# A change to a kernel

A Trainium2 kernel in Tile. Each change is traced through the code before it is run; then its result is given, and at the end why.

## The inputs

From the reference program:

~~~python
D_MODEL = 1024
BATCH = 1
SEQ = 512
DEPTH = 2
HEAD_DIM = 128
ROT_DIM = HEAD_DIM // 4
ROPE_THETA = 500000.0
DIL_PAIRS = ((128, 1), (512, 4), (2048, 16))
N_GROUPS = len(DIL_PAIRS)
A_HEADS = D_MODEL // HEAD_DIM
A_WIDTH = A_HEADS * HEAD_DIM
A_QKV = N_GROUPS * A_WIDTH
B_HEADS = D_MODEL // HEAD_DIM
B_KEY = 128
B_VAL = 128
B_WIDTH = B_HEADS * B_VAL
CHUNK = 64
MEM_LEN = 256
MEM_HEADS = 4
MEM_WIDTH = MEM_HEADS * HEAD_DIM
MIX_WIDTH = A_WIDTH + MEM_WIDTH
IN_A = 3 * A_QKV + MEM_WIDTH + MIX_WIDTH
IN_B = 3 * B_HEADS * B_KEY + MEM_WIDTH + MIX_WIDTH
N_A_LAYERS = (DEPTH + 1) // 2
N_B_LAYERS = DEPTH // 2
EPS = 1e-6
ATTN_SCALE = 1.0 / math.sqrt(HEAD_DIM)
GRID_W = 64
CTX_LEN = 256
HEAD_DIM_2 = 64
ROPE_BASE = 10000.0
NORM_EPS = 1e-6
NEG_INF = -1e30
Q_BLOCK = 128
DIFF_HEADS = 4
DIFF_WIDTH = DIFF_HEADS * 2 * HEAD_DIM_2
NA_HEADS = 8
NA_WIDTH = NA_HEADS * HEAD_DIM_2
NA_MAX_ROWS = 8
NA_COLS = 16
AB_Q_COLS = DIFF_WIDTH + NA_WIDTH
GQA_HEADS = 16
def setup_inputs(seed=0):
    out = dict(first_inputs(seed))
    for name, value in second_inputs(seed + 1).items():
        if name != "x":
            out[name + "_2"] = value
    return out
def setup_inputs(seed=0):
    import zlib
    import numpy as np
    out = dict(_drawn_inputs(seed))
    spreads = {}
    factors = {'q_gain_a': 8.0,
     'k_gain_a': 8.0,
     'mem_norm_gain': 8.0,
     'mem_q_gain': 8.0,
     'mem_k_gain': 8.0,
     'norm_g_2': 8.0,
     'diff_lambda_2': 23.491,
     'diff_sub_g_2': 31.535,
     'na_rpb_2': 8.0,
     'attn_sinks_2': 8.0,
     'final_g_2': 32.052}
    for name, (base, spread) in spreads.items():
        noise = np.random.default_rng([zlib.crc32(name.encode()), seed]).standard_normal(out[name].shape)
        drawn = base * np.exp(spread * noise) if base else spread * noise
        out[name] = jnp.asarray(drawn.astype(out[name].dtype))
    for name, factor in factors.items():
        out[name] = (out[name] * factor).astype(out[name].dtype)
    return out
~~~

## The kernel

This version passes the check below. Parts that the changes do not touch are left out, as marked.

~~~python
import heapq
import math
from contextlib import ExitStack
import numpy as np
import concourse.bass as bass
import concourse.tile as tile
from concourse import mybir
F32 = mybir.dt.float32
F32R = mybir.dt.float32r
I32 = mybir.dt.int32
U8 = mybir.dt.uint8
AF = mybir.ActivationFunctionType
ALU = mybir.AluOpType
AX = mybir.AxisListType
PSUM = bass.MemoryType.PSUM
DRAM = bass.MemoryType.DRAM
D = 1024
S = 512
NT = 4
KC = 8
EPS = 1e-6
NEG = -1e30
def _constants():
    p = np.arange(128)
    c = {}
    c["ident"] = np.eye(128)
    j = np.arange(256)
    dist = 128 + p[:, None] - j[None, :]
    c["mask0"] = np.where((dist >= 0) & (dist <= 128), 0.0, NEG)
    dd = p[:, None] - p[None, :]
    c["mask1"] = np.where(dd >= 0, 0.0, NEG)
    c["mask2"] = np.where((dd >= 0) & (dd % 4 == 0), 0.0, NEG)
    c["invf"] = np.tile((500000.0 ** (-np.arange(0, 32, 2, dtype=np.float32) / np.float32(32))).astype(np.float32), (128, 1))
    c["tri"] = (p[:, None] <= p[None, :]) * 1.0
    c["sfx"] = (p[:, None] > p[None, :]) * 1.0
    d = np.arange(128)
    rot = np.zeros((128, 128))
    lo = d[d % 32 < 16]
    rot[lo + 16, lo] = -1.0
    rot[lo, lo + 16] = 1.0
    c["rot"] = rot
    cols, off, parts = {}, 0, []
    for k, v in c.items():
        cols[k] = (off, v.shape[1])
        off += v.shape[1]
        parts.append(v.astype(np.float32))
    return np.concatenate(parts, axis=1), cols
CST, CCOL = _constants()
LEVELS = (64, 32, 16, 8, 4, 2, 1)
def _axial():
    t = np.arange(S)
    inv = np.float32(10000.0) ** (-np.arange(16, dtype=np.float32) / np.float32(16))
    ar = (t // 64).astype(np.float32)[:, None] * inv
    ac = (t % 64).astype(np.float32)[:, None] * inv
    ang = np.concatenate([ar, ar, ac, ac], axis=-1).astype(np.float32)
    cs = np.stack([np.cos(ang).T, np.sin(ang).T], axis=1).astype(np.float32)
    return np.ascontiguousarray(np.concatenate([cs, cs], axis=0)).reshape(128, 2 * S)
AXIAL = _axial()
BLO = (0, 0, 1, 2)
BHI = (2, 3, 4, 4)
BOFF = (0, 256, 640, 1024)
def _swa_mask():
    i = np.arange(128)[:, None]
    j = np.arange(384)[None, :]
    return np.where(np.abs(i - (j - 128)) <= 128, 0.0, NEG).astype(np.float32)
def _na_index():
    q = np.arange(128)
    out = []
    for i in (0, 1, 3):
        qc, qr = 16 * i + q // 8, q % 8
        k = np.arange(BLO[i] * 128, BHI[i] * 128)
        kc, kr = k // 8, k % 8
        st = np.clip(qc - 8, 0, 48)
        ok = (kc[None, :] >= st[:, None]) & (kc[None, :] < st[:, None] + 16)
        dr = kr[None, :] - qr[:, None] + 7
        dc = np.clip(kc[None, :] - qc[:, None] + 15, 0, 30)
        out.append(np.where(ok, dr * 31 + dc, 465))
    return np.concatenate(out, axis=1)
NA_INDEX = _na_index()
NA_OFF = (0, 256, 256, 640)
FPARTS = ((0, 6), (6, 12), (12, 18), (18, 22))
def _level_masks():
    s = np.arange(128)[:, None]
    t = np.arange(128)[None, :]
    m = [((s // (2 * b) == t // (2 * b)) & (s % (2 * b) < b))[:, np.arange(128) % (2 * b) >= b] for b in LEVELS] + [s == t]
    return np.concatenate(m, axis=1).astype(np.float32)
LMASK = _level_masks()
MANUAL = False
AHEAD = 2
WBUFS = (3, 3)
# ... lines 91 to 97 stand in the diff
    kp = 1024 // n
    return np.ascontiguousarray(w[:, cols].reshape(k // 128 // kp, kp, 128, n).transpose(0, 2, 1, 3)).reshape(-1, 128, 1024)
def _chunks(w, *cols):
    return np.concatenate([_pieces(w, np.asarray(c)) for c in cols])
KORD = (8, 9, 10, 11, 0, 1, 2, 3, 4, 5, 6, 7)
def layout(inp):
    f = {k: np.asarray(v) for k, v in inp.items()}
    a = np.arange
    cat = np.concatenate
    o = {}
    o["cst"] = CST
    o["lmask"] = LMASK
    o["x"] = f["x"][0]
    o["mem"] = f["mem"][0]
    pos = f["positions"][0]
    o["pos"] = np.ascontiguousarray(cat([pos.reshape(4, 128).T, pos.reshape(128, 4)], axis=1))
    col = lambda g: g.reshape(-1, 8, 128).transpose(2, 0, 1)
    o["gcols"] = np.ascontiguousarray(cat([col(f["norm_gain"]), col(f["mem_norm_gain"]), col(f["norm_g_2"])], axis=1))
    wa = f["w_in_a"][0]
    cols = [a(9216, 9728)]
    for b in range(4):
        h = b * 256 + a(256)
        for g in range(3):
            cols.append(cat([g * 1024 + h, 3072 + g * 1024 + h]))
        cols.append(cat([6144 + 1024 + h, 6144 + 2048 + h]))
        cols.append(6144 + h)
    cols += [9728 + 1024 + a(512), 9728 + a(512), 9728 + 512 + a(512)]
    o["wA"] = _chunks(wa, *cols)
    rows = cat([k * 128 + a(128) for k in KORD])
    o["wOA"] = _chunks(f["w_out_a"][0][rows], a(512), 512 + a(512))
    o["wMKV"] = cat([_chunks(f["w_mem_kv"][l], a(512), 512 + a(512)) for l in range(2)])
    qk = np.stack([f["q_gain_a"][0], f["k_gain_a"][0]], axis=0)
    o["gA_row"] = np.ascontiguousarray(qk[:, :, 0:32]).reshape(1, 192)
    o["gA_col"] = np.ascontiguousarray(qk.reshape(6, 128).T)
    o["gM_col"] = np.ascontiguousarray(np.stack([f["mem_q_gain"], f["mem_k_gain"]], axis=1).reshape(4, 128).T)
    wb = f["w_in_b"][0]
    cols = []
    for b in range(4):
        h = b * 256 + a(256)
        cols += [cat([1024 + h, 2048 + h]), h]
    cols += [3072 + a(512), 3584 + 1024 + a(512), 3584 + a(512), 3584 + 512 + a(512)]
    o["wB"] = _chunks(wb, *cols)
    o["wOB"] = _chunks(f["w_out_b"][0][rows], a(512), 512 + a(512))
    o["lbl"] = np.ascontiguousarray(f["lb_logits"].reshape(2, 4, 256).transpose(1, 0, 2)).reshape(4, 512)
    o["gB_col"] = np.ascontiguousarray(f["o_gain_b"][0].reshape(128, 1))
    aw = f["ada_w_2"]
    o["wADA"] = np.ascontiguousarray(aw.reshape(2, 8, 128, 6, 1024).transpose(0, 3, 1, 2, 4)).reshape(96, 128, 1024)
    ab = f["ada_b_2"].reshape(2, 6, 4, 256)
    abp = np.zeros((2, 6, 4, 32, 256), np.float32)
    abp[:, :, :, 0:2] = ab[:, :, :, None]
    o["bADA"] = abp.reshape(12, 128, 256)
    cc = np.stack([f["c_2"][0], f["c_ctx_2"]], axis=0)
    o["cc"] = np.ascontiguousarray(cc.reshape(2, 8, 128).transpose(2, 1, 0)).reshape(128, 16)
    o["ctx"] = f["ctx_2"][0]
    o["axial"] = AXIAL
    o["swa"] = _swa_mask()
    o["final_g"] = f["final_g_2"].reshape(1, 1024)
    o["lam"] = f["diff_lambda_2"].reshape(1, 256)
    o["gS_col"] = np.ascontiguousarray(f["diff_sub_g_2"].reshape(128, 1))
    o["sinks"] = f["attn_sinks_2"].reshape(1, 16)
    rpb = f["na_rpb_2"][0].reshape(8, 465)
    rpb = cat([rpb, np.full((8, 1), NEG, np.float32)], axis=1)
    o["nab"] = np.ascontiguousarray(rpb[:, NA_INDEX])
    wab = f["w_in_ab_2"][0]
    cols = []
    for q0, k0, v0 in ((512, 2048, 2560), (0, 1024, 1536)):
        cols.append(v0 + a(512))
        for h in range(4):
            cols.append(cat([c + h * 128 + a(128) for c in (q0, k0)]))
    o["wAB"] = _chunks(wab, *cols)
    o["wOAB"] = _chunks(f["w_out_ab_2"][0].reshape(8, 128, 1024)[list(KORD2)].reshape(1024, 1024), a(512), 512 + a(512))
    row = []
    for gp in range(2):
        for hq in range(4):
            for g in (2 * gp, 2 * gp + 1):
                row.append((4 * g + hq) * 64 + a(64))
    row = cat(row)
    o["wC"] = _chunks(f["w_in_c_2"][0], 1024 + a(512), *row.reshape(8, 128))
    o["wOC"] = _chunks(f["w_out_c_2"][0][row], a(512), 512 + a(512))
    for l in range(2):
# ... lines 178 to 180 left out
        o[f"wG{l}"] = cat([_pieces(w2[p0 * 128:p1 * 128], ch * 512 + a(512)) for p0, p1 in FPARTS for ch in range(2)])
# ... lines 182 to 188 left out
class Builder:
# ... lines 190 to 207 left out
    def poll(self):
        go = True
        while go:
            go = False
            for w in list(self.waits):
                if w[0]():
                    self.waits.remove(w)
# ... lines 215 to 253 left out
    def mm3(self, out, sh, sl, mh, ml, start, stop):
        self.mm(out, sh, mh, start, False)
        self.mm(out, sh, ml, False, False)
        self.mm(out, sl, mh, False, stop)
# ... lines 258 to 327 left out
    def act(self, get, kc, p):
        self.until(lambda: get() is not None and kc in get().lo)
        return (get().hi if p == 0 else get().lo)[kc]
    def tok(self, get, t, done, c0=0, w=512, ncols=512, stat=None):
        stat = stat or self.nat
        return Bank([128, w], [(lambda pt: pt, lambda kc, kk, p, W: stat(self.act(get, kc, p), t),
                                lambda kc, kk, p, W: W[p][:, kk * ncols + c0:kk * ncols + c0 + w])], done)
    def tok2(self, get, t, done, c0=0, ncols=256):
        reg = [(lambda pt, a=a: pt[:, a], lambda kc, kk, p, W, a=a: self.nat(self.act(get, kc, p), t + a),
                lambda kc, kk, p, W: W[p][:, kk * ncols + c0:kk * ncols + c0 + 256]) for a in range(2)]
        return Bank([128, 2, 256], reg, done)
    def feat(self, get, c0, done, ncols=512):
        return Bank([128, S], [(lambda pt: pt, lambda kc, kk, p, W: W[p][:, kk * ncols + c0:kk * ncols + c0 + 128],
                                lambda kc, kk, p, W: self.act(get, kc, p))], done)
    def feat2(self, get, cs, done, ncols=256):
        reg = [(lambda pt, a=a: pt[:, a], lambda kc, kk, p, W, c=c: W[p][:, kk * ncols + c:kk * ncols + c + 128],
                lambda kc, kk, p, W: self.act(get, kc, p)) for a, c in enumerate(cs)]
# ... lines 345 to 362 left out
    def norm_new(self, nt, g, sh, where, outs):
        N = Split()
        N.nt, N.g, N.sh, N.where, N.outs = nt, g, sh, where, outs
        N.ss, N.xn, N.n = self.sm([128, nt, 2], f"nss{nt}"), {}, 0
        return N
    def norm_half(self, N, t, ch, xs):
        junk = self.s2([128, 512], name="junk")
        self.nc.scalar.activation(out=junk, in_=xs, func=AF.Square, accum_out=N.ss[:, t, ch:ch + 1])
    def norm_row(self, N, t, xh):
# ... lines 372 to 375 left out
        for ch in range(2):
            xn = self.s2([128, 512], name="xn")
            if ch == 0:
                nc.scalar.activation(out=xn, in_=xh[ch], func=AF.Copy, scale=r)
            else:
                nc.vector.tensor_scalar(out=xn, in0=xh[ch], scalar1=r, scalar2=None, op0=ALU.mult)
            N.xn[t, ch] = xn
# ... lines 383 to 427 left out
    def norm_load(self, srcs, first=False):
        nc = self.nc
        xs = []
        for t, src in enumerate(srcs):
# ... lines 432 to 435 left out
            else:
                x = [self.s2([128, 512], name="xin") for _ in range(2)]
                for ch in range(2):
                    nc.scalar.dma_start(out=x[ch], in_=src[:, ch * 512:(ch + 1) * 512])
            xs.append(x)
        return xs
    def norm_in(self, srcs, g, sh, where, xs=None):
        hT = Split()
        N = self.norm_new(len(srcs), g, sh, where, hT)
        xs = xs or self.norm_load(srcs)
        for t, x in enumerate(xs):
            for ch in range(2):
                self.norm_half(N, t, ch, x[ch])
# ... lines 449 to 470 left out
    def setup(self):
        nc = self.nc
        self.ada_i, self.mods, self.modc = 0, {}, {}
# ... lines 474 to 527 left out
    def ada_end(self, l, v, acc):
        nc = self.nc
        if v % 3 == 2:
            m = self.dram.tile([128, 256], F32, name=f"mod{l}{v}", tag=f"mod{l}{v}")
            nc.scalar.dma_start(out=m, in_=acc)
            self.mods[l, v] = m
# ... lines 534 to 544 left out
    def gate_row(self, l, r, v, ch):
        t = self.s2([128, 2, 256], name="gate")
        src = self.mods[l, v].rearrange("(j u) c -> j u c", u=32)[2 * ch:2 * ch + 2, r, :]
        self.nc.scalar.dma_start(out=t, in_=src.partition_broadcast(128))
        return t.rearrange("p a c -> p (a c)")
# ... lines 550 to 584 left out
        st = {"n": 0}
# ... lines 586 to 608 left out
        st = {}
# ... lines 610 to 686 left out
    def plan_out(self, name, norm, before):
        st = {"x": {}}
        def start(ch):
            if ch == 0:
# ... lines 691 to 698 left out
            return [self.tok(lambda: self.yT, t, lambda pt, t=t: done(ch, t, pt)) for t in range(NT)]
        def done(ch, t, pt):
            x, N = st["x"][t], st["N"]
            xs = x[:, ch * 512:(ch + 1) * 512]
            self.nc.vector.tensor_tensor(out=xs, in0=pt, in1=xs, op=ALU.add)
            if N is not None:
                self.norm_half(N, t, ch, xs)
            if ch == 1:
# ... lines 707 to 709 left out
        for ch in range(2):
            self.chunk(name, 6 * ch, 6, 2, lambda ch=ch: start(ch), hold=HOLD * ch)
# ... lines 712 to 756 left out
    def rotate(self, tk, gr, i):
        nc = self.nc
        T = self.CS[gr]
        sl = slice(2 * i, 2 * i + 2)
        ab = self.s2([128, 2, 2, 4, 32], name="rota")
        nc.gpsimd.tensor_tensor(out=ab[:, 0], in0=tk[:, :, :, 0:32], in1=T[:, 0, sl], op=ALU.mult)
        nc.gpsimd.tensor_tensor(out=ab[:, 1, :, :, 0:16], in0=tk[:, :, :, 16:32], in1=T[:, 1, sl, :, 0:16], op=ALU.mult)
        nc.gpsimd.tensor_tensor(out=ab[:, 1, :, :, 16:32], in0=tk[:, :, :, 0:16], in1=T[:, 1, sl, :, 16:32], op=ALU.mult)
        nc.gpsimd.tensor_tensor(out=tk[:, :, :, 0:32], in0=ab[:, 0], in1=ab[:, 1], op=ALU.add)
    def plan_a(self):
# ... lines 767 to 773 left out
        def later():
# ... lines 775 to 777 left out
            yield XWAIT
# ... lines 779 to 805 left out
    def plan_batch_a(self, b):
        nc = self.nc
        p0 = 4 + 18 * b
        st = {"P": {}, "V": {}, "sc": 0, "h": {}}
# ... lines 810 to 820 left out
        def qk(g):
# ... lines 822 to 831 left out
            for hh in range(2):
                qT, kT = T[hh], T[2 + hh]
                if g == 0:
                    P = self.s4([128, 4, 256], name="P0")
# ... lines 836 to 847 left out
                else:
                    if hh == 0:
                        st["PP", g] = self.s4([128, 2, 4, 128], name="P12")
                    P = st["PP", g][:, hh]
# ... lines 852 to 854 left out
                    for r in range(4):
                        sl = slice(r * 128, r * 128 + 128)
                        self.mm(ps[:, r, :], qT[:, sl], kT[:, sl], True, True)
# ... lines 858 to 886 left out
    def groups_a(self, b, st):
# ... lines 888 to 922 left out
        P = st["P"]
# ... lines 924 to 1010 left out
        st = {"f": [], "v": []}
# ... lines 1012 to 1033 left out
    def gla(self, b, st):
# ... lines 1035 to 1040 left out
        for i in range(2):
            f, sl = st["f"][i], slice(2 * i, 2 * i + 2)
            nc.scalar.activation(out=t1[:, sl], in_=f, func=AF.Abs)
            nc.vector.scalar_tensor_tensor(out=bb[:, sl], in0=f, scalar=0.0, in1=bc(lb, 2), op0=ALU.min, op1=ALU.add)
            nc.scalar.activation(out=t1[:, sl], in_=t1[:, sl], func=AF.Exp, scale=-1.0)
            nc.scalar.activation(out=t1[:, sl], in_=t1[:, sl], func=AF.Ln, bias=1.0)
            yield 1.0
        for i in range(2):
            f, sl = st["f"][i], slice(2 * i, 2 * i + 2)
            nc.vector.tensor_tensor(out=bb[:, sl], in0=bb[:, sl], in1=t1[:, sl], op=ALU.subtract)
            nc.vector.tensor_tensor(out=kk[:, sl], in0=bb[:, sl], in1=f, op=ALU.subtract)
            nc.gpsimd.tensor_tensor(out=t1[:, sl], in0=bb[:, sl], in1=bc(la, 2), op=ALU.subtract)
# ... lines 1053 to 1106 left out
        def score(n, p):
# ... lines 1108 to 1111 left out
            for h in range(2):
                for t in range(4):
                    sl = slice(t * 128, t * 128 + 128)
                    self.mm(ps[:, h, t], X[:, h, sl], w(X[:, h, sl]), True, True)
# ... lines 1116 to 1118 left out
        def diagonal():
            mk = self.lmask[:, 448:576].unsqueeze(1).to_broadcast([128, 4, 128])
            for h in range(2):
                ps = self.ps([128, 4, 128], "pA")
                for t in range(4):
                    sl = slice(t * 128, t * 128 + 128)
                    self.mm(ps[:, t, :], kT[:, h, sl], qT[:, h, sl], True, True)
# ... lines 1126 to 1256 left out
    def diff_job(self, h, U, Kc, Kx, Vc, Vx, nt, dst, end, turn=None):
# ... lines 1258 to 1262 left out
        st = {"n": 0}
        nb = 2 if Kx is None else 6
        def fin(t, P):
# ... lines 1266 to 1281 left out
        for t in range(nt):
            ts = slice(t * 128, t * 128 + 128)
            P = [(self.s4 if nb == 6 else self.s2)([128, nb * 128], name="dP") for _ in range(2)]
# ... lines 1285 to 1311 left out
            self.spawn(self.after(DWAIT, fin(t, P[0])))
# ... lines 1313 to 1323 left out
    def plain_pair(self, U, K, V, c0, dst, end):
        nc = self.nc
        for a in range(2):
            P = self.s2([128, 2, 256], name="cP")
# ... lines 1328 to 1354 left out
    def band_pair(self, U, Kc, Kx, Vc, Vx, vcol, bias, sink, dst, view, end, turn, small=False):
        nc = self.nc
        N = [(BHI[i] - BLO[i]) * 128 for i in range(4)]
# ... lines 1358 to 1362 left out
        st = {"n": 0}
        def head(a):
# ... lines 1365 to 1370 left out
            for ip in range(2):
                sl = slice(2 * ip, 2 * ip + 2)
# ... lines 1373 to 1376 left out
                nc.vector.tensor_reduce(out=m[:, 0, sl], in_=psc, op=ALU.max, axis=AX.X)
# ... lines 1378 to 1383 left out
                nc.vector.tensor_tensor(out=m[:, 0, sl], in0=m[:, 0, sl], in1=m[:, 1, sl], op=ALU.max)
                if sink is not None:
                    nc.vector.tensor_scalar(out=m[:, 0, sl], in0=m[:, 0, sl], scalar1=sink[a], scalar2=-1.0,
                                            op0=ALU.max, op1=ALU.mult)
                else:
                    nc.vector.tensor_scalar(out=m[:, 0, sl], in0=m[:, 0, sl], scalar1=-1.0, scalar2=None, op0=ALU.mult)
# ... lines 1390 to 1463 left out
        st = {"V": {}, "n": 0}
# ... lines 1465 to 1576 left out
        st = {}
# ... lines 1578 to 1598 left out
            nc.sync.dma_start(out=st["sk"], in_=self.I["sinks"][0].partition_broadcast(128))
            def donek(gp, pt):
                k = yield from self.rope(pt)
                K = st["K"][gp]
                self.stack_k(k, [(K[a][:, 0], K[a][:, 1]) for a in range(2)])
            def donev(t, pt):
                if t == 0:
                    st["Vx"] = self.s4([128, 4, 256], name="Vx")
                nc.scalar.activation(out=st["Vx"][:, t:t + 2], in_=pt, func=AF.Copy)
            return ([self.feat(lambda: self.hT, 128 * gp, lambda pt, gp=gp: self.spawn(donek(gp, pt))) for gp in range(2)] +
                    [self.tok2(lambda: self.hT, t, lambda pt, t=t: donev(t, pt), c0=256, ncols=512) for t in (0, 2)])
        def queries(p):
            gp, hq = p // 4, p % 4
            def start():
                self.until(lambda: self.att_turn >= 2 * p - 2)
                return [self.feat(lambda: self.hT, 0, lambda pt: self.spawn(doneq(pt)), ncols=128)]
            def doneq(pt):
                q = yield from self.rope(pt)
                U = self.s4([128, 2, S], F32R, name="U")
                Ul = [U[:, 0], U[:, 1]]
                self.stack_q(q, Ul, 0.125)
                yield 3.0
                K, Kc, sk = st["K"][gp], st["Kc"][gp], st["sk"]
                def bias(a, i):
                    o = 128 if i == 0 else 0
                    return st["swa"][:, o:o + (BHI[i] - BLO[i]) * 128]
                def dst():
                    self.y[p] = self.hp.tile([128, S], F32, tag=f"c{p}", name="y")
                    return self.y[p]
                hd = [4 * (2 * gp + a) + hq for a in range(2)]
                yield from self.band_pair(Ul, [(Kc[:, a, 0], Kc[:, a, 1]) for a in range(2)],
                                          [(K[a][:, 0], K[a][:, 1]) for a in range(2)], lambda j: st["Vc"][:, j],
                                          lambda j: st["Vx"][:, j], lambda a: (2 * gp + a) * 64, bias,
                                          [sk[:, d:d + 1] for d in hd], dst, lambda z: z,
                                          lambda: self.ydone.add(("x", p)), 2 * p, small=True)
            self.chunk("wC", 4 + p, 1, 8, start)
        self.call(begin)
        self.chunk("wC", 0, 4, 2, ctx_kv)
        self.chunk("wC", 0, 4, 2, x_kv)
        for p in range(8):
            queries(p)
        self.plan_out2(1)
        self.call(self.dump2("c1m"))
        if self.stop == "c1m":
            return
        self.plan_ffn(1)
        self.call(self.dump2("c1"))
    def plan_out2(self, l):
        order = KORD2 if l == 0 else range(8)
        def split():
            nc = self.nc
            for pos, kc in enumerate(order):
                yield lambda: ("x", kc) in self.ydone and (l == 1 or ("c", kc) in self.ydone)
                for S_, y, n in ((self.yT, self.y, S), (self.yTc, self.yc if l == 0 else None, 256)):
                    if y is None:
                        continue
                    hl = (self.s4 if n == S else self.s2)([128, 2, n], F32R, name="yT")
                    nc.scalar.activation(out=hl[:, 0], in_=y[kc], func=AF.Copy)
                    nc.vector.tensor_tensor(out=hl[:, 1], in0=y[kc], in1=hl[:, 0].bitcast(F32), op=ALU.subtract)
                    S_.hi[pos], S_.lo[pos] = hl[:, 0], hl[:, 1]
                yield 0.2
        def load():
            yield lambda: len(self.yT.lo) == 8
            for t in ([4, 5] if l == 0 else []) + list(range(4)):
                x = self.s4([128, D], name="x")
                self.nc.scalar.dma_start(out=x, in_=self.xd[t] if t < 4 else self.I["ctx"][(t - 4) * 128:(t - 3) * 128, :])
                self.rows[t] = x
        def begin():
            self.yT, self.yTc, self.rows = Split(), Split(), {}
            self.spawn(split())
            self.spawn(load())
        self.call(begin)
        def norm():
            self.nhT, self.nhTc = Split(), Split()
            g, s = self.modc[l, 4], self.modc[l, 3]
            N = {"x": self.norm_new(NT, g[:, 0], s[:, 0], self.x_places(), self.nhT)}
            if l == 0:
                N["c"] = self.norm_new(2, g[:, 1], s[:, 1], self.c_places(), self.nhTc)
            return N
        self.out2(f"wO{'AB' if l == 0 else 'C'}", 0, 4, l, 2, lambda: self.yT, lambda: self.yTc, norm)
# ... lines 1679 to 1689 stand in the diff
            if which != "x" and l == 0:
                bs = [self.tok(getc, t, lambda pt, t=t: done(ch, 4 + t, pt)) for t in range(2)] + bs
            return bs
        def done(ch, t, pt):
# ... lines 1694 to 1700 stand in the diff
            e = nc.vector if (ch == 1 and norm is not None) else nc.gpsimd
            e.tensor_tensor(out=xs, in0=xs, in1=tm, op=ALU.add)
            if norm is None:
                return
            N = st["N"]["x" if t < 4 else "c"]
# ... lines 1706 to 1712 stand in the diff
                        nc.scalar.dma_start(out=self.xd[t], in_=self.rows[t])
        for ch in range(2):
            for which in (("x", "c") if l == 0 and v == 2 and ch == 0 else ("xc",)):
                self.chunk(name, p0 + n * ch, n, 2, lambda ch=ch, which=which: start(ch, which),
                           hold=min(HOLD, n) if ch and norm is not None else 0)
    def final(self, N, t):
        nc = self.nc
        s = self.sm([128, 1], "nsum")
        nc.gpsimd.tensor_tensor(out=s, in0=N.ss[:, t, 0:1], in1=N.ss[:, t, 1:2], op=ALU.add)
        r = self.rstd(s, 1, D, "nrm")
        for ch in range(2):
# ... lines 1724 to 1730 stand in the diff
        def begin():
            self.hT, self.hTc = self.nhT, self.nhTc
        self.call(begin)
        def hidden(blk, st, k):
            w = {}
            def start():
                if k == 0:
                    st["u"], st["uc"] = Split(), Split()
                bs = [self.feat(lambda: self.hT, 0, done1, ncols=256), self.feat(lambda: self.hT, 128, done3, ncols=256)]
                if both:
                    bs = [self.feat2(lambda: self.hTc, (0, 128), donec)] + bs
                return bs
            def done1(pt):
                w["sg"] = self.s2([128, S], name="sg")
                nc.scalar.activation(out=w["sg"], in_=pt, func=AF.Silu)
            def split(ut, out, n):
                hl = (self.s4 if n == S else self.s2)([128, 2, n], F32R, name="u")
                nc.scalar.activation(out=hl[:, 0], in_=ut, func=AF.Copy)
                nc.vector.tensor_tensor(out=hl[:, 1], in0=ut, in1=hl[:, 0].bitcast(F32), op=ALU.subtract)
                out.hi[k], out.lo[k] = hl[:, 0], hl[:, 1]
            def done3(pt):
                ut = self.s2([128, S], name="ut")
                nc.vector.tensor_tensor(out=ut, in0=pt, in1=w["sg"], op=ALU.mult)
                split(ut, st["u"], S)
            def donec(pt):
                sg = self.s2([128, 2, 256], name="sgc")
                nc.scalar.activation(out=sg[:, 0], in_=pt[:, 0], func=AF.Silu)
                nc.vector.tensor_tensor(out=sg[:, 1], in0=pt[:, 1], in1=sg[:, 0], op=ALU.mult)
                split(sg[:, 1], st["uc"], 256)
            self.chunk(f"wF{l}", 2 * blk, 2, 4, start)
        def norm():
            if l == 0:
                self.nhT, self.nhTc = Split(), Split()
                g, s = self.modc[1, 1], self.modc[1, 0]
                self.xd = [self.dram.tile([128, D], F32, name=f"xe{t}", tag=f"xe{t}") for t in range(NT)]
                return {"x": self.norm_new(NT, g[:, 0], s[:, 0], self.x_places(), self.nhT),
                        "c": self.norm_new(2, g[:, 1], s[:, 1], self.c_places(), self.nhTc)}
            N = self.norm_new(NT, None, None, None, None)
            N.row = self.row(self.I["final_g"][0], name="FG")
            return {"x": N}
        p = 0
        for part, (b0, b1) in enumerate(FPARTS):
            st = {}
            for blk in range(b0, b1):
                hidden(blk, st, blk - b0)
            n = (b1 - b0) // 2
            last = part == len(FPARTS) - 1
            self.out2(f"wG{l}", p, n, l, 5, lambda st=st: st["u"], lambda st=st: st["uc"], norm if last else None,
                      final=last and l == 1)
            p += 2 * n
    def dump2(self, stop):
        def fn():
            if self.stop == stop:
                self.drain()
                for t in self.rows:
                    self.nc.sync.dma_start(out=self.out[t * 128:(t + 1) * 128, :], in_=self.rows[t])
        return fn
def build(tc, I, out, stop=None):
    Builder(tc, I, out, stop).run()
def kernel(**inputs):
    import concourse.bacc as bacc
    from concourse.bass_utils import run_bass_kernel_spmd
    arrays = layout(inputs)
    nc = bacc.Bacc("TRN2", target_bir_lowering=False, num_devices=1)
    aps = {k: nc.dram_tensor(f"in_{k}", v.shape, mybir.dt.from_np(v.dtype), kind="ExternalInput").ap()
           for k, v in arrays.items()}
    out = nc.dram_tensor("out_x", (S, D), F32, kind="ExternalOutput").ap()
    with tile.TileContext(nc) as tc:
        build(tc, aps, out)
    r = run_bass_kernel_spmd(nc, [{f"in_{k}": v for k, v in arrays.items()}], core_ids=[0])
    return r.results[0]["out_x"].reshape(1, S, D)
~~~

## The check

Each version is built for the chip and then run in the instruction-level simulator with its race detector on. The run must end, and the outputs must be finite and agree with the reference within bounds. A version can fail by a data race, a semaphore race, a deadlock, NaN or inf, wrong values, a read of memory that it has not written, or a refusal by the build. The simulator fills memory that was never written with NaN and refuses most reads of bytes that still belong to an earlier tile. Tile gives a tile its slot at its first write; tiles of one tag take their slots in the order in which the code first writes them, while other ready work may be reordered; a deadlock over slots is found when the kernel is built.

## Change 1, to the kernel above

~~~diff
--- before.py
+++ after.py
@@ -91,7 +91,7 @@
 HOLD = 2
 N4, N2 = 17, 21
 DWAIT, DSTEP, BSTEP, BWAIT, INFLIGHT = 5.0, 2.5, 1.2, 4.0, 2
-XWAIT = 2.7
+XWAIT, GEARLY = 2.7, 1
 KORD2 = (4, 5, 6, 7, 0, 1, 2, 3)
 def _pieces(w, cols):
     k, n = w.shape[0], len(cols)
@@ -1679,11 +1679,15 @@
     def out2(self, name, p0, n, l, v, get, getc, norm, final=False):
         nc = self.nc
         st = {}
+        def gates(ch):
+            return [self.gate_row(l, r, v, ch) for r in range(2 if l == 0 else 1)]
         def start(ch, which):
             if ch == 0 and which != "c":
                 st["N"] = norm() if norm is not None else None
             if which != "c":
                 st["g"] = None
+                if l >= GEARLY and (l, v) in self.mods:
+                    st["g"] = gates(ch)
             bs = []
             if which != "c":
                 bs = [self.tok(get, t, lambda pt, t=t: done(ch, t, pt)) for t in range(4)]
@@ -1694,7 +1698,7 @@
             sl = slice(ch * 512, ch * 512 + 512)
             self.until(lambda: t in self.rows)
             if st["g"] is None:
-                st["g"] = [self.gate_row(l, r, v, ch) for r in range(2 if l == 0 else 1)]
+                st["g"] = gates(ch)
             xs = self.rows[t][:, sl]
             tm = self.s2([128, 512], name="gt")
             nc.vector.tensor_tensor(out=tm, in0=pt, in1=st["g"][t // 4], op=ALU.mult)
@@ -1706,7 +1710,8 @@
             self.norm_half(N, t % 4, ch, xs)
             if ch == 1:
                 if final:
-                    self.final(N, t)
+                    for u in ((), (0,), (1,), (2, 3))[t]:
+                        self.final(N, u)
                 else:
                     self.norm_row(N, t % 4, [self.rows[t][:, 0:512], self.rows[t][:, 512:]])
                     if v == 5 and t < 4:
@@ -1724,7 +1729,8 @@
             sl = slice(ch * 512, ch * 512 + 512)
             o = self.s2([128, 512], name="fin")
             nc.vector.scalar_tensor_tensor(out=o, in0=self.rows[t][:, sl], scalar=r, in1=N.row[:, sl], op0=ALU.mult, op1=ALU.mult)
-            nc.sync.dma_start(out=self.out[t * 128:(t + 1) * 128, sl], in_=o)
+            e = nc.sync if ch == 0 else nc.scalar
+            e.dma_start(out=self.out[t * 128:(t + 1) * 128, sl], in_=o)
     def plan_ffn(self, l):
         nc = self.nc
         both = l == 0
~~~

### Trace

1. Hunks in the diff's order.
   - `XWAIT, GEARLY = 2.7, 1`: one new module constant.
   - `gates(ch)` wraps the old list of `gate_row` calls. Each call makes one `[128, 2, 256]` F32 tile from `s2`, 2 KiB per partition, filled by a scalar-queue DMA from a DRAM tile `self.mods[l, v]`.
   - `start` now calls `gates(ch)` when `l >= GEARLY and (l, v) in self.mods`.
   - `done` keeps the lazy path through `gates(ch)`.
   - The final norm of rows 0 and 1 moves one call later, and rows 2 and 3 are finished in the call of t=3. This touches `N.ss`, `self.rows` and the small tiles of `final`.
   - The store of the column half 512..1023 moves from `nc.sync` to `nc.scalar`.

2. The constants. `XWAIT` stays 2.7, so `yield XWAIT` is unaffected. `GEARLY` is a module global, read in `start`. `l` takes 0 and 1, so layer 0 never enters the new branch and keeps its two lazy gates. The new branch covers l=1 with v=2 (`wOC`) and v=5 (`wG1`).

3. Does `gates` see the right names? `l`, `v` and `self` are parameters of `out2`, and `gates` is defined before `start` and `done`. With l=1, `range(1)` gives one tile, and `st["g"][t // 4]` for t=0..3 gives index 0. Context banks are added only for `l == 0`, so index 1 is never asked for at l=1.

4. Can the early DMA read gate values not yet written? `ada_end` allocates `m`, issues `dma_start(out=m, in_=acc)`, and only then sets `self.mods[l, v] = m`. The guard therefore admits only a tile whose write is already in the code. Both are DMAs on the scalar queue. The Trainium skill's DMA page says a shared queue does not order a dependent DMA, so queue position is not enough. `m` is a pool tile and the gate reads a view of it, so the dependency is traced and a wait on the first DMA's completion is emitted. If the key is absent, `st["g"]` stays None and `done` loads lazily as before.

5. Can `st["g"]` hold the wrong column half? One entry serves both halves. `start(0)` now loads columns 0..511, and `done(0, 0..3)` uses them; `start(1)` replaces it with columns 512..1023. If `start(1)` ran before `done(0, 3)`, row 3 would take the wrong gate.
   The earlier version answers this. There `start(1)` set `st["g"] = None`; a late `done(0, 3)` would have refilled it with half 0, and every `done(1, t)` would have found it non-None and multiplied by half 0. That would spoil 512 columns in several rows and fail the values. The passing version thus shows `start(1)` following all `done(0, t)` calls, for every part including those with hold 0. The change does not touch `chunk`, and `gate_row` contains no `until`, so it cannot reorder these calls. Each FFN part also has its own `st` dictionary through its own `out2` call.

6. Slot pressure from the earlier gate. The tile was first written in the first `done`; now it is first written at `start`, with its last read in `done(ch, 3)`. Its life grows by the matmul span of one chunk, and one extra slot among the 21 suggested by `N2` is occupied there.
   - FFN, l=1: `hidden` uses `sg` and `ut`, each consumed in the same or next callback, while `u` goes to `s4` when `n == S`. `both` is false, so `sgc` does not exist. Few `s2` tiles stand open at `start`.
   - `wOC`, v=2: `start(0)` may run while the last `band_pair` jobs still allocate, since `act` waits for each `kc` in `yT.lo`. A pair with `small=True` may use `s2` heavily, but its allocations and the pool construction are left out, so the peak is not countable. For l=1, the printed `split` and `load` take `s4` tiles only.
   A cycle would need tiles opened before the gate's release to fill all remaining slots and themselves wait for the gate. The gate is released by outputs of `wOC`, which need all attention jobs, so this is a real dependency. The printed lines add only one tile to it and show no full pool.

7. The delayed final, by hand. The tok banks are listed t=0,1,2,3.
   - t=0: the tuple `()` calls nothing.
   - t=1: `final(N, 0)`; row 0 had its second half added and `ss[:, 0, 1]` filled in the preceding call.
   - t=2: `final(N, 1)`.
   - t=3: `final(N, 2)` then `final(N, 3)`; `norm_half(N, 3, 1, xs)` stands above the loop.
   All four rows are finished exactly once. Does it depend on call order? Yes: row 2 is complete at t=3 only if callbacks come in list order. The dispatch lines are left out; the banks are presented in that order, and nothing in the diff changes it.
   `N` is `st["N"]["x"]` throughout, and the rows are kept in `self.rows`, so no tile is renamed in between. The row tiles live slightly longer, but only the final outputs follow them.

8. The moved store. `o` is an SBUF `[128, 512]` F32 tile and `self.out` is F32 DRAM: a plain copy without cast, legal from ACT as HWDGE. The two halves write disjoint columns, so their unordered completion is harmless. Is there a wait cycle on ACT? The store needs the vector `scalar_tensor_tensor`, which needs `r` and `N.row`; all are earlier in code. A later Square activation may queue behind it, but no input of that store depends on that later activation. Reuse of the `fin` slot waits for the traced DMA reader.

9. Weighing. No stale read, lost row or wrong gate half follows from the printed lines. The riskiest new access is the early gate DMA: `(l, v) in self.mods` closes its data side, and the reset in the earlier `start(1)` closes the half mix-up. What remains is a slot deadlock in `wOC`, possible only if the unseen attention peak was already at the pool's limit. Second comes an unlisted callback order for the final rows. The forecast is that the version will pass.

Verdict before the run: it passes the check (chance of passing: 83 in 100).

### Result

The version passed the check.

## Why change 1 passed

A near version produced NaN or inf:

~~~text
output 0 (1, 512, 1024): relative error nan (under 2e-2 is asked for); farthest at (0, 384, 0): nan for -0.4227367639541626; 131072 of 524288 elements are not finite
~~~

From that version to this one:

~~~diff
--- before.py
+++ after.py
@@ -92,5 +92,5 @@
 N4, N2 = 17, 21
 DWAIT, DSTEP, BSTEP, BWAIT, INFLIGHT = 5.0, 2.5, 1.2, 4.0, 2
-XWAIT = 2.7
+XWAIT, GEARLY = 2.7, 1
 KORD2 = (4, 5, 6, 7, 0, 1, 2, 3)
 def _pieces(w, cols):
@@ -1680,4 +1680,6 @@
         nc = self.nc
         st = {}
+        def gates(ch):
+            return [self.gate_row(l, r, v, ch) for r in range(2 if l == 0 else 1)]
         def start(ch, which):
             if ch == 0 and which != "c":
@@ -1685,4 +1687,6 @@
             if which != "c":
                 st["g"] = None
+                if l >= GEARLY and (l, v) in self.mods:
+                    st["g"] = gates(ch)
             bs = []
             if which != "c":
@@ -1695,5 +1699,5 @@
             self.until(lambda: t in self.rows)
             if st["g"] is None:
-                st["g"] = [self.gate_row(l, r, v, ch) for r in range(2 if l == 0 else 1)]
+                st["g"] = gates(ch)
             xs = self.rows[t][:, sl]
             tm = self.s2([128, 512], name="gt")
@@ -1707,8 +1711,6 @@
             if ch == 1:
                 if final:
-                    st["fin"] = st.get("fin", []) + [t]
-                    for u in st["fin"][:-1] if t < 3 else st["fin"]:
+                    for u in ((), (0,), (1,), (2, 3))[t]:
                         self.final(N, u)
-                        st["fin"].remove(u)
                 else:
                     self.norm_row(N, t % 4, [self.rows[t][:, 0:512], self.rows[t][:, 512:]])
~~~

The easiest place to break is the postponed final norm, where one call must finish two rows. The line `for u in ((), (0,), (1,), (2, 3))[t]:` is a fixed table: the calls for t=0..3 finish nothing, row 0, row 1, then rows 2 and 3. Each row gets one `self.final(N, u)`, after its second half was added.

The near version kept a list instead. Run by hand, `st["fin"]` is `[0]`, then `[0, 1]` with 0 removed, then `[1, 2]` with 1 removed, then `[2, 3]`. For t<3 the slice `[:-1]` is a copy, but at t=3 the loop walks `st["fin"]` itself. After `final` for 2, `st["fin"].remove(u)` leaves `[3]`; the iterator stands at index 1 and stops. Row 3 is never finished.

The message fits exactly: the element it names as farthest is at position 384 = 3 × 128, and 131072 = 128 × 1024 elements are not finite. Those output bytes were never stored, and the simulator fills unwritten memory with NaN. The deciding rule is Python's iteration over a list being shortened; it comes from the code, and no skill page is involved.

The early gate stays sound because `ada_end` sets `self.mods[l, v] = m` only after the DMA that fills `m` is in the code.

On a chip. No chip run of this version is shown, and a pass in the simulator leaves that open.

The trace in hindsight. The forecast was right. Step 7 decided it: it expanded the table and found all four rows finished exactly once, which is the property that the near version lost. Steps 6 and 7 rested on left-out lines: the peak of `s2` tiles during attention and the order in which the callbacks run. The pass settles both for this build: no slot deadlock was found, and row 2 was complete when the t=3 call finished it. It also bears out step 5's answer that no gate half is replaced too early.

To carry over. When work is postponed from one loop call to a later one, write out which items each call finishes, through the last call, and check that any loop that removes from a list walks a copy of it. An output row whose store is skipped shows up here as NaN, not as a race.
